# A change to a kernel

A Trainium2 kernel in raw Bass. Each change is traced through the code before it is run; then its result is given, and at the end why.

## The inputs

From the reference program:

~~~python
D_MODEL = 1024
BATCH = 1
SEQ = 512
DEPTH = 2
CHUNK = 64
N_MIXERS = 2
HEAD_SIZE = 64
N_HEADS = D_MODEL // HEAD_SIZE
D_FF = 4 * D_MODEL
CONV_WIDTH = 3
D_DECAY_LORA = 64
D_AAA_LORA = 64
D_MV_LORA = 32
D_GATE_LORA = 160
N_CONV_LAYERS = (DEPTH + 1) // 2
N_RWKV_LAYERS = DEPTH // 2
N_VRES = max(N_RWKV_LAYERS - 1, 0)
N_MOD = 6
NORM_EPS = 1e-6
GN_EPS = 64e-5
N_A_LAYERS = DEPTH // 2
N_B_LAYERS = DEPTH - N_A_LAYERS
GDN_HEADS = 8
GDN_DK = 128
GDN_DV = 128
GDN_KDIM = GDN_HEADS * GDN_DK
GDN_VDIM = GDN_HEADS * GDN_DV
QKV_DIM = 2 * GDN_KDIM + GDN_VDIM
GDN_PROJ_DIM = QKV_DIM + GDN_VDIM + 2 * GDN_HEADS
CONV_WIDTH_2 = 4
SB_HEADS = 8
SB_DH = D_MODEL // SB_HEADS
SB_DIM = SB_HEADS * SB_DH
Q_BLOCK = 128
D_FF_2 = -(-8 * D_MODEL // (3 * 256)) * 256
EPS = 1e-6
_drawn_inputs = setup_inputs
def setup_inputs(seed=0):
    out = dict(first_inputs(seed))
    for name, value in second_inputs(seed + 1).items():
        if name != "x":
            out[name + "_2"] = value
    return out
def setup_inputs(seed=0):
    import zlib
    import numpy as np
    out = dict(_drawn_inputs(seed))
    spreads = {}
    factors = {'rw_w1': 8.0,
     'rw_w2': 8.0,
     'rw_a0': 7.363,
     'rw_a1': 7.137,
     'rw_a2': 7.176,
     'rw_k_k': 2.97,
     'rw_ln_w': 7.011,
     'rw_ln_b': 8.0,
     'attn_norm_2': 5.245,
     'ffn_norm_2': 5.213,
     'gdn_o_gain_2': 8.0,
     'kv_norm_2': 24.507,
     'k_gain_2': 24.186,
     'sb_q_gain_2': 23.656}
    for name, (base, spread) in spreads.items():
        noise = np.random.default_rng([zlib.crc32(name.encode()), seed]).standard_normal(out[name].shape)
        drawn = base * np.exp(spread * noise) if base else spread * noise
        out[name] = __import__('jax').numpy.asarray(drawn.astype(out[name].dtype))
    for name, factor in factors.items():
        out[name] = (out[name] * factor).astype(out[name].dtype)
    return out
~~~

## The kernel

This version passes the check below. Parts that the changes do not touch are left out, as marked.

~~~python
from contextlib import ExitStack
import numpy as np
import concourse.bass as bass
from concourse import mybir
from concourse.alu_op_type import AluOpType as ALU
F32 = mybir.dt.float32
F32R = mybir.dt.float32r
ACT = mybir.ActivationFunctionType
SCRATCH = 4096
P = 128
T = 512
KT = 8
# ... lines 13 to 15 left out
    at = 0
# ... lines 17 to 51 left out
STREAM = {
    "cin": (12, 8, 256), "cout": (4, 8, 256), "m1": (32, 8, 256), "m2": (32, 16, 128),
    "lwa": (1, 8, 256), "lg": (1, 8, 160), "rkv": (12, 8, 256), "wo": (4, 8, 256),
    "gab": (1, 8, 128), "gin": (16, 8, 256), "gout": (4, 8, 256), "kv": (8, 8, 256), "sq": (4, 8, 256),
    "so": (4, 8, 256), "gu": (44, 8, 256), "dn": (32, 11, 128), "ada": (48, 4, 512),
}
def order():
    out = []
    def add(name, a, b):
        out.extend((name, i) for i in range(a, b))
# ... lines 62 to 68 left out
            add("dn", 16 * layer + 8 * g, 16 * layer + 8 * g + 8)
    add("cin", 0, 12)
    add("cout", 0, 4)
    mlp(0)
    for i in range(40):
        out.insert(2 * i + 1, ("ada", 8 + i))
    add("lwa", 0, 1)
    add("lg", 0, 1)
    add("rkv", 0, 12)
    add("wo", 0, 4)
    mlp(1)
    add("gab", 0, 1)
# ... lines 81 to 88 stand in the diff
class Tally:
    def __init__(self, handle):
        self.handle, self.n, self.value, self.final = handle, 0, {}, False
    def up(self, *step):
        self.n += 1
        if not self.final and step in self.value:
            raise ValueError(f"{self.handle.name} {step} counted twice")
        if self.final and self.value.get(step) != self.n:
            raise ValueError(f"{self.handle.name} {step} counted otherwise")
        self.value[step] = self.n
        return self.handle, 1
    def at(self, *step):
        return self.handle, (self.value[step] if self.final else 1)
# ... lines 102 to 124 left out
    def then_inc(self, sem, n):
        return self
# ... lines 127 to 133 left out
    def wait_ge(self, sem, value):
        pass
# ... lines 136 to 138 left out
    def wait_ge(self, sem, value):
        if self.reached.get(sem.name, 0) < value:
            self.reached[sem.name] = value
            self.e.wait_ge(sem, value)
# ... lines 143 to 160 left out
def build(nc, x, cols, tab, w, lo2, out):
    ctx = ExitStack()
    with ctx:
        at = [SCRATCH + 128]
# ... lines 165 to 172 left out
        HH = place("HH", [P, KT, T], F32R)
        HL = place("HL", [P, KT, T], F32R)
# ... lines 175 to 223 left out
        hi, half, out_act = tally("weight_high"), tally("input_high"), tally("out_activated")
# ... lines 225 to 228 left out
        scan_vec, gdn_vec, att_vec = tally("scan_vector"), tally("gdn_vector"), tally("att_vector")
        took, scaled = tally("input_read"), tally("weight_scaled")
# ... lines 231 to 233 left out
        number = {sched[pos]: j for j, pos in enumerate(chunk)}
        def shape(j):
            return STREAM[sched[chunk[j]][0]]
        def runs(name, a, n):
            return [number[name, i] for i in range(a, a + n)]
        J = {"conv_in": runs("cin", 0, 12), "conv_out": runs("cout", 0, 4), "r": runs("rkv", 0, 4),
             "k": runs("rkv", 4, 4), "v": runs("rkv", 8, 4), "wo": runs("wo", 0, 4), "ab": runs("gab", 0, 1),
             "gout": runs("gout", 0, 4), "kk": runs("kv", 0, 4), "vv": runs("kv", 4, 4), "qq": runs("sq", 0, 4),
             "so": runs("so", 0, 4), "lora": runs("lwa", 0, 1) + runs("lg", 0, 1)}
# ... lines 243 to 251 left out
        for tag, js in J.items():
            for n, j in enumerate(js):
# ... lines 254 to 256 left out
                elif tag == "vv":
                    spent[j] = ("vv", 4 * n + 3)
# ... lines 259 to 262 left out
            flush[key] = list(pending)
            for b in pending:
                sml.use(("mod", b), mod, b)
            pending.clear()
        def plan_upto(key, j):
            take[key] = []
            while j < len(chunk) and done[0] <= chunk[j]:
                name, i = sched[done[0]]
                take[key].append(done[0])
                done[0] += 1
                if name == "ada" and i % 2:
                    pending.append(i // 2)
# ... lines 275 to 281 stand in the diff
        turn = [sum(1 for p in range(pos) if p % 3 == pos % 3) for pos in range(len(sched))]
        def landed(pos):
            return s_st[pos % 3], 16 * (turn[pos] + 1)
        def sync_load(e, pos):
            name, i = sched[pos]
            _, kt, c = STREAM[name]
            if pos >= 3:
                before, b = sched[pos - 3]
                if before == "ada":
                    e.wait_ge(*ada.at(b, 3))
                else:
                    e.wait_ge(*lo.at(number[before, b]))
# ... lines 294 to 312 left out
        def scalar_take(e, key):
            for pos in take[key]:
                if sched[pos][0] != "ada":
                    scalar_high(e, number[sched[pos]])
        def vector_take(e, key):
            vector_columns(e, key)
            for pos in take[key]:
# ... lines 320 to 322 left out
                else:
                    if name == "lwa":
                        vector_scale(e, pos)
                    vector_low(e, number[sched[pos]])
# ... lines 327 to 422 left out
            e.tensor_tensor(v, g, g, ALU.mult).then_inc(*norm_vec.up("both", "g2"))
            e.wait_ge(*norm_vec.at("both", "g2"))
            e.tensor_scalar(v, v, 1e-6, None, ALU.add).then_inc(*norm_vec.up("both", "v"))
            yield
            e.wait_ge(*norm_act.at("both", "exp"))
            e.tensor_tensor(t, r, r, ALU.mult).then_inc(*norm_vec.up("both", "r2"))
            e.wait_ge(*norm_vec.at("both", "r2"))
            e.tensor_tensor(t, t, v, ALU.mult).then_inc(*norm_vec.up("both", "r"))
            e.wait_ge(*norm_vec.at("both", "r"))
            e.tensor_scalar(t, t, -0.5, 1.5, ALU.mult, ALU.add).then_inc(*norm_vec.up("both", "s"))
            e.wait_ge(*norm_vec.at("both", "s"))
            e.tensor_tensor(t, t, r, ALU.mult).then_inc(*norm_vec.up("both", "rstd"))
            e.wait_ge(*norm_vec.at("both", "rstd"))
            e.tensor_tensor(v, v, t, ALU.mult).then_inc(*norm_vec.up("both", "root"))
            e.tensor_tensor(r, g, CC[:, b:b + 8], ALU.mult).then_inc(*norm_vec.up("both", "gain"))
# ... lines 438 to 466 left out
        def scalar_rms(e, tag, eps=1e-6):
            e.table("natural_log_exp_and_others")
            e.wait_ge(*norm_mm.at(tag))
            scalar_rsqrt(e, RST[:, :], sml.tile(("rms", tag))[:, :], 1.0 / D, eps, norm_act, tag)
        def vector_rms(e, tag, eps=1e-6):
            e.wait_ge(*norm_act.at(tag, "exp"))
            if tag == "sb":
# ... lines 474 to 481 left out
        def vector_split(e, tag, gcol, bcol, of=None, ks=range(KT)):
            def low(k):
                e.wait_ge(*half.at(tag, k))
                t = tmp.tile(("split", tag, k))
                if bcol:
                    e.scalar_tensor_tensor(out=HL[:, k, :], in0=t, scalar=bcol(k), in1=HH[:, k, :].bitcast(F32),
                                           op0=ALU.add, op1=ALU.subtract).then_inc(*norm_vec.up(tag, "lo", k))
                else:
                    e.tensor_tensor(HL[:, k, :], t, HH[:, k, :].bitcast(F32),
# ... lines 491 to 501 left out
        def read(tag, last, k):
            return took.at(tag, k) if k < KT - 1 else mm.at(*last)
        def scalar_split(e, tag, bcol, free, of=None):
            if free and not of:
                e.wait_ge(*mm.at(*free))
            for k in range(KT):
                e.wait_ge(*norm_vec.at(tag, "t", k))
                if of:
                    e.wait_ge(*read(of, free, k))
                e.activation(HH[:, k, :], tmp.tile(("split", tag, k)), ACT.Identity,
                             bias=bcol(k) if bcol else 0.0).then_inc(*half.up(tag, k))
        def split_high(tag):
            return lambda k: half.at(tag, k)
        def split_low(tag):
            return lambda k: norm_vec.at(tag, "lo", k)
        def tensor_group(e, tag, n, group, k, H, L, high, low):
# ... lines 518 to 521 left out
            if k == 0:
                for m in group:
                    e.wait_ge(*big.free((tag, m)))
            if n == 0:
                e.wait_ge(*high(k))
            for m in group:
                ps, cs = big.tile((tag, m)), slice(P * (m - first), P * (m - first) + P)
                e.matmul(ps[:, :], wh[:, k, cs], H[:, k, :], start=(k == 0), stop=False)
                e.matmul(ps[:, :], wl[:, k, cs], H[:, k, :], start=False, stop=False)
            if n == 0:
                e.wait_ge(*low(k))
            for m in group:
                ps, cs = big.tile((tag, m)), slice(P * (m - first), P * (m - first) + P)
# ... lines 535 to 541 stand in the diff
                tensor_columns(e, ("take", j))
                _, kt, c = shape(j)
                e.wait_ge(*lo.at(j))
                tiles = [n * (c // P) + i for i in range(c // P)]
                for group in ([tiles] if n == 0 else [[m] for m in tiles]):
                    for k in range(0 if n else begun, kt):
                        if norm and n == 0 and k == kt - 1:
                            tensor_rms(e, norm)
                        tensor_group(e, tag, n, group, k, H, L, high, low)
                    if after and hooked:
                        for m in group:
                            after(m)
        def plan_residual(tag, squares):
# ... lines 555 to 561 left out
        def vector_residual(e, tag, gcol, layer, which, then=None):
            for m, ks in residual_turns(tag, then):
                if m % (8 // len(J[tag])) == 0:
                    vector_take(e, ("take", J[tag][m * len(J[tag]) // 8]))
                for k in ks[0]:
                    vector_low_input(e, then, k)
# ... lines 568 to 575 left out
                for k in ks[1]:
                    vector_low_input(e, then, k)
        def vector_low_input(e, tag, k):
            e.wait_ge(*half.at(tag, k))
            e.scalar_tensor_tensor(out=HL[:, k, :], in0=X[:, k, :], scalar=UNSCALED[tag](k),
                                   in1=HH[:, k, :].bitcast(F32), op0=ALU.mult,
                                   op1=ALU.subtract).then_inc(*norm_vec.up(tag, "lo", k))
        UNSCALED = {"ffn0": lambda k: col("ffn_norm", k), "ffn1": lambda k: col("ffn_norm", 8 + k),
                    "kv": lambda k: col("kv_norm", k), "attn1": lambda k: col("attn_norm", 8 + k)}
        def residual_turns(tag, then):
            for m in range(8):
                if not then:
                    yield m, ((), ())
                elif tag in ("gout", "so"):
# ... lines 590 to 592 left out
        def scalar_residual(e, tag, squares, then=None, before=None):
            for m, ks in residual_turns(tag, then):
                if m % (8 // len(J[tag])) == 0:
                    scalar_take(e, ("take", J[tag][m * len(J[tag]) // 8]))
                for k in ks[0]:
                    scalar_high_input(e, then, k, read(tag, (tag, 7), k))
# ... lines 599 to 604 left out
        def scalar_high_input(e, tag, k, free):
            e.wait_ge(*free)
            e.activation(HH[:, k, :], X[:, k, :], ACT.Identity, scale=UNSCALED[tag](k)).then_inc(*half.up(tag, k))
# ... lines 608 to 612 left out
        def plan_conv():
# ... lines 614 to 619 left out
            for n, j in enumerate(J["conv_in"]):
                plan_take(j)
                for m in (2 * n, 2 * n + 1):
                    if m % 6 in (0, 2):
                        big.use(("conv_in", m), out_act, "conv_in", m)
                        tmp.use(("gate", m), out_vec, "u", m + 1)
                    elif m % 6 in (1, 3):
# ... lines 627 to 631 left out
        def conv_high(k):
            return out_act.at("conv_hi", k)
        def conv_low(k):
            return out_vec.at("conv_lo", k)
        def tensor_conv(e):
# ... lines 637 to 639 left out
            tensor_dense(e, "conv_in", HH, HL, split_high("conv"), split_low("conv"))
            tensor_columns(e, ("need", "conv_out"))
            tensor_dense(e, "conv_out", GH, GL, conv_high, conv_low)
        def scalar_conv(e):
# ... lines 644 to 651 left out
            for n, j in enumerate(J["conv_in"]):
                scalar_take(e, ("take", j))
                for m in (2 * n, 2 * n + 1):
                    k = 2 * (m // 6) + m % 2
                    if m % 6 in (0, 2):
                        e.wait_ge(*mm.at("conv_in", m))
                        e.wait_ge(*tmp.free(("gate", m)))
                        e.activation(tmp.tile(("gate", m)), big.tile(("conv_in", m))[:, :],
                                     ACT.Copy).then_inc(*out_act.up("conv_in", m))
                    elif m % 6 in (4, 5):
                        e.wait_ge(*out_vec.at("y", m))
                        e.wait_ge(*mod_mm.at(1))
                        e.activation(GH[:, k, :], CV[:, m % 2, :], ACT.Identity).then_inc(*out_act.up("conv_hi", k))
            scalar_residual(e, "conv_out", "mlp0")
        def vector_conv(e):
# ... lines 667 to 694 left out
            for n, j in enumerate(J["conv_in"]):
                vector_take(e, ("take", j))
                for m in (2 * n, 2 * n + 1):
# ... lines 698 to 701 left out
                    if m % 6 in (1, 3):
                        e.wait_ge(*out_act.at("conv_in", m - 1))
# ... lines 704 to 718 left out
                    elif m % 6 in (4, 5):
# ... lines 720 to 722 left out
                        e.wait_ge(*out_act.at("conv_hi", k))
# ... lines 724 to 737 left out
        def plan_up(tag):
            for n, j in enumerate(J[tag]):
                plan_take(j)
                for m in (2 * n, 2 * n + 1):
                    big.use((tag, m), out_act, tag, "relu", m)
                    tmp.use((tag, m), out_vec, tag, m)
        def up_high(tag):
            return lambda k: out_act.at(tag, "high", k)
        def up_low(tag):
            return lambda k: out_vec.at(tag, k)
        def scalar_up(e, tag, before):
            for n, j in enumerate(J[tag]):
                scalar_take(e, ("take", j))
                for m in (2 * n, 2 * n + 1):
# ... lines 752 to 754 left out
                    e.activation(t, big.tile((tag, m))[:, :], ACT.Relu).then_inc(*out_act.up(tag, "relu", m))
                    e.wait_ge(*out_act.at(tag, "relu", m))
                    e.activation(t, t, ACT.Square).then_inc(*out_act.up(tag, "square", m))
                    e.wait_ge(*out_act.at(tag, "square", m))
                    e.wait_ge(*mm.at(*before))
                    e.activation(GH[:, m, :], t, ACT.Identity).then_inc(*out_act.up(tag, "high", m))
        def vector_up(e, tag):
            for n, j in enumerate(J[tag]):
                vector_take(e, ("take", j))
                for m in (2 * n, 2 * n + 1):
                    e.wait_ge(*out_act.at(tag, "high", m))
# ... lines 766 to 774 left out
        def tensor_mlp(e, a):
            tensor_columns(e, ("need", f"mlp{a}"))
            tensor_rms(e, f"mlp{a}")
            for g in range(2):
                tensor_dense(e, f"up{a}{g}", HH, HL, split_high(f"mlp{a}"), split_low(f"mlp{a}"))
# ... lines 780 to 806 left out
        def gate_high(tag):
            return lambda k: out_act.at(tag, "high", k)
        def gate_low(tag):
            return lambda k: out_vec.at(tag, "low", k)
        def scalar_gate(e, tag, before, norm):
            for n, j in enumerate(J[tag]):
                scalar_take(e, ("take", j))
                if n == 0 and norm:
                    scalar_rms(e, norm)
                t = tmp.tile((tag, n))
                e.wait_ge(*out_vec.at(tag, "scaled", n))
                e.activation(t, t, ACT.Silu).then_inc(*out_act.up(tag, "silu", n))
                e.wait_ge(*out_vec.at(tag, "value", n))
                e.wait_ge(*mm.at(*before))
                e.activation(GH[:, n, :], t, ACT.Identity).then_inc(*out_act.up(tag, "high", n))
        def vector_gate(e, tag, norm):
            for n, j in enumerate(J[tag]):
                vector_take(e, ("take", j))
                if n == 0 and norm:
                    vector_rms(e, norm)
                    e.wait_ge(*norm_vec.at(norm, "rstd"))
# ... lines 828 to 832 left out
                e.wait_ge(*out_act.at(tag, "silu", n))
# ... lines 834 to 838 left out
                e.wait_ge(*out_act.at(tag, "high", n))
# ... lines 840 to 846 left out
        def tensor_swiglu(e, a):
            for g in range(2):
                tensor_dense(e, f"gu{a}{g}", HH, HL, split_high(f"ffn{a}"), split_low(f"ffn{a}"),
                             norm=None if g else f"ffn{a}")
                tensor_dense(e, f"dn{a}{g}", GH, GL, gate_high(f"gu{a}{g}"), gate_low(f"gu{a}{g}"))
        def scalar_swiglu(e, a, before, squares, then):
            for g in range(2):
                scalar_gate(e, f"gu{a}{g}", (f"dn{a}0", 7) if g else before, None if g else f"ffn{a}")
                scalar_residual(e, f"dn{a}{g}", squares if g else None, then if g else None, (f"gu{a}1", 21))
        def vector_swiglu(e, a, then):
            for g in range(2):
                vector_gate(e, f"gu{a}{g}", None if g else f"ffn{a}")
                vector_residual(e, f"dn{a}{g}", None, 0, 0, then if g else None)
# ... lines 860 to 875 left out
        def plan_projections():
# ... lines 877 to 881 left out
            big.use(("lora", 0), out_act, "lora", 1)
            plan_mix("G")
            plan_take(J["lora"][1])
            big.use(("lora", 2), out_act, "lora", 2)
            big.use(("lora", 3), out_act, "lora", 3)
            for tag in "rkv":
                plan_mix(tag)
                for n, j in enumerate(J[tag]):
                    plan_take(j)
                    for m in (2 * n, 2 * n + 1):
                        big.use((tag, m), out_act, tag, m)
# ... lines 893 to 898 left out
        def tensor_lora(e):
# ... lines 900 to 904 left out
            for tag, c0 in (("h", 0), ("d", P)):
                for k in range(KT):
                    e.wait_ge(*norm_vec.at(tag, "lo", k))
                    for part, (a, b) in enumerate(((wh, HH), (wl, HH), (wh, HL))):
# ... lines 909 to 913 left out
                    else:
                        o.then_inc(*took.up(tag, k))
# ... lines 916 to 921 left out
            for k in range(KT):
                e.wait_ge(*half.at("mixG", k))
                for i, c0 in ((2, 0), (3, 32)):
                    ps = big.tile(("lora", i))
                    e.matmul(ps[:, :], wh[:, k, c0:c0 + P], HH[:, k, :], start=(k == 0), stop=False)
                    e.matmul(ps[:, :], wl[:, k, c0:c0 + P], HH[:, k, :], start=False, stop=False)
                e.wait_ge(*norm_vec.at("mixG", "lo", k))
                for i, c0 in ((2, 0), (3, 32)):
                    o = e.matmul(big.tile(("lora", i))[:, :], wh[:, k, c0:c0 + P], HL[:, k, :], start=False,
# ... lines 931 to 933 left out
                if k < KT - 1:
                    o.then_inc(*took.up("G", k))
        def tensor_projections(e):
# ... lines 937 to 941 left out
            for tag in "rkv":
                tensor_dense(e, tag, HH, HL, split_high("mix" + tag), split_low("mix" + tag),
                             lambda m: next(pre) if 1 < m < 2 + AHEAD else None, tag == "v")
            return {("pre", 0): pre}
        def scalar_lora(e, i):
# ... lines 947 to 949 left out
            e.activation(into[r0:r1, :], big.tile((run, bank))[r0:r1, :], fn).then_inc(*out_act.up("lora", i))
        def scalar_projections(e):
# ... lines 952 to 954 left out
            for k in range(KT):
# ... lines 956 to 958 left out
                e.activation(HH[:, k, :], tmp.tile(("ht", k)), ACT.Identity,
                             bias=modcol(1, 0, k)).then_inc(*half.up("h", k))
            for k in range(KT):
                e.wait_ge(*scan_pool.at("diff", k))
                e.wait_ge(*took.at("h", k))
                e.activation(HH[:, k, :], VV[:, k, :], ACT.Identity).then_inc(*half.up("d", k))
# ... lines 965 to 972 left out
            for tag, then in (("r", "k"), ("k", "v"), ("v", None)):
                for n, j in enumerate(J[tag]):
                    scalar_take(e, ("take", j))
                    for m in (2 * n, 2 * n + 1):
# ... lines 977 to 979 left out
                        e.activation(KEPT[tag][:, m, :], big.tile((tag, m))[:, :],
                                     ACT.Copy).then_inc(*out_act.up(tag, m))
# ... lines 982 to 984 left out
        def vector_mix(e, tag, n):
            def low(k):
                e.wait_ge(*half.at("mix" + tag, k))
                e.tensor_tensor(HL[:, k, :], tmp.tile(("split", "mix" + tag, k)), HH[:, k, :].bitcast(F32),
# ... lines 989 to 998 left out
        def vector_projections(e):
# ... lines 1000 to 1003 left out
            def low(k):
                e.wait_ge(*half.at("h", k))
                e.tensor_tensor(HL[:, k, :], HT[:, k, 1:T + 1], HH[:, k, :].bitcast(F32),
# ... lines 1007 to 1014 left out
            for k in range(KT):
                e.wait_ge(*half.at("d", k))
                e.tensor_tensor(HL[:, k, :], VV[:, k, :], HH[:, k, :].bitcast(F32),
# ... lines 1018 to 1042 left out
        st0, j0 = wo0 % 3, number["wo", 0] % 3
# ... lines 1044 to 1179 left out
        def tensor_pre(e, m):
# ... lines 1181 to 1183 left out
            e.wait_ge(*out_act.at("lora", 3))
# ... lines 1185 to 1229 left out
                o = e.matmul(prep_b.tile(("at", m))[rows(hh), 64 * c:64 * c + 64], RI[b][rows(hh), c, 128:192],
                             tb("idk", rows(hh)), start=True, stop=True)
# ... lines 1232 to 1296 left out
            e.activation(RH[b][:, :, 64:128], h64(prep_b.tile(("at", m))[:, :]),
                         ACT.Copy).then_inc(*scan_act.up("at", m))
# ... lines 1299 to 1313 left out
        def vector_pre(e, m):
# ... lines 1315 to 1319 left out
            e.wait_ge(*out_act.at("k", m))
            e.tensor_scalar(T6, KK[:, m, :], col("k_k", m), None, ALU.mult).then_inc(*scan_vec.up("kk", m))
# ... lines 1322 to 1376 left out
            e.tensor_tensor(TT[b][:, :, :], BG[b][:, :, 128:192], over(tb2("up"), 8),
                            ALU.mult).then_inc(*scan_vec.up("t00", m))
# ... lines 1379 to 1387 left out
        def pool_pre(e, m):
# ... lines 1389 to 1395 left out
            e.wait_ge(*scan_vec.at("kk", m))
            e.tensor_tensor(BP[:, :], T6, T5, ALU.mult).then_inc(*scan_pool.up("b0", m))
            e.wait_ge(*scan_act.at("em", m))
            e.wait_ge(*out_act.at("r", m))
# ... lines 1400 to 1546 left out
        def scalar_post(e, m):
# ... lines 1548 to 1565 left out
            e.activation(HH[:, m, :], KK[:, m, :], ACT.Identity).then_inc(*scan_act.up("high", m))
            yield
        def vector_post(e, m):
# ... lines 1569 to 1614 left out
            e.tensor_tensor(HL[:, m, :], y, HH[:, m, :].bitcast(F32), ALU.subtract).then_inc(*scan_vec.up("low", m))
            yield
        def tensor_wo(e, n):
# ... lines 1618 to 1620 left out
            for k in range(3):
                tensor_group(e, "wo", 0, [0, 1], k, HH, HL, scan_high, scan_low)
            yield
            for k in range(3, 7):
                tensor_group(e, "wo", 0, [0, 1], k, HH, HL, scan_high, scan_low)
# ... lines 1626 to 1644 left out
        def tensor_rwkv(e):
            begun = tensor_projections(e)
            e.wait_ge(*out_act.at("v", 7))
# ... lines 1648 to 1650 left out
            tensor_dense(e, "wo", HH, HL, scan_high, scan_low, begun=7)
# ... lines 1652 to 1657 left out
        def vector_rwkv(e):
            begun = vector_projections(e)
            e.wait_ge(*mm.at("v", 7))
            e.wait_ge(*out_act.at("v", 7))
# ... lines 1662 to 1666 left out
        def pool_rwkv(e):
# ... lines 1668 to 1678 left out
            e.wait_ge(*out_act.at("v", 7))
# ... lines 1680 to 1695 left out
        SETS = []
# ... lines 1697 to 1722 left out
        def gdn_order():
            ahead_ = [("project", h) for h in range(8) for _ in range(GDN_PROJECT)]
            out, ahead_ = ahead_[:24], ahead_[24:]
            for h in range(9):
                for i in range(GDN_FRONT):
# ... lines 1728 to 1737 left out
                    if h == 8:
                        if i % 2 == 0 and i < 14:
                            out.append(("split", i // 2))
                        if i % 2 and i > 6:
                            out.append(("gout", 0))
# ... lines 1743 to 1751 left out
        def plan_weights(h, n):
# ... lines 1753 to 1756 left out
            due.extend((number[sched[pos]], part) for pos in take["take", j] for part in range(2))
# ... lines 1758 to 1818 left out
        def plan_gdn():
# ... lines 1820 to 1829 left out
            in_turn(GDN, {"project": plan_project, "head": plan_head, "low": plan_low, "split": no_steps,
                          "take": plan_weights_late, "gout": plan_gout})
            plan_settle("gdn", len(due))
            plan_residual("gout", "ffn0")
        def tensor_project(e, h):
            for n, j in enumerate(J[f"gin{h}"]):
# ... lines 1836 to 1838 left out
                for r in (2 * n, 2 * n + 1):
# ... lines 1840 to 1842 left out
                    for k in range(KT):
                        e.wait_ge(*norm_vec.at("attn0", "lo", k))
                        for part, (a, b) in enumerate(((wh, HH), (wl, HH), (wh, HL))):
# ... lines 1846 to 1890 left out
        def tensor_sums(e, h, r):
            sq = SETS[h % 2][("e", "w")[r]]
            e.wait_ge(*gdn_b.free(("sums", h)))
            e.wait_ge(*gdn_act.at("square", h, r))
            for c2 in range(4):
                o = e.matmul(gdn_b.tile(("sums", h))[:, 4 * r + c2:4 * r + c2 + 1], sq[:, P * c2:P * c2 + P],
# ... lines 1897 to 2029 left out
        def scalar_head(e, h):
# ... lines 2031 to 2051 left out
            e.activation(tiny(h, 3), tiny(h, 1), ACT.Ln).then_inc(*gdn_act.up("norm", h, "ln"))
            e.wait_ge(*gdn_act.at("norm", h, "ln"))
            e.activation(tiny(h, 3), tiny(h, 3), ACT.Exp, scale=-0.5).then_inc(*gdn_act.up("norm", h, "exp"))
# ... lines 2055 to 2094 left out
        def vector_head(e, h):
# ... lines 2096 to 2138 left out
            e.wait_ge(*gdn_act.at("norm", h, "exp"))
            newton(e, nk, nk2, sk, "norm", h)
            e.wait_ge(*gdn_vec.at("norm", h, "rstd"))
# ... lines 2142 to 2149 left out
            e.tensor_tensor(TTh[:, :, :], AL[:, :, 64:128], bc(tg2("up")), ALU.mult).then_inc(*gdn_vec.up("t00", h))
# ... lines 2151 to 2235 left out
        def tensor_gout(e):
            e.wait_ge(*lo.at(J["gout"][0]))
            e.wait_ge(*gdn_act.at("raw", 7, 3))
            for k in range(7):
                tensor_group(e, "gout", 0, [0, 1], k, HH, HL, out_high, out_low)
                yield
        def tensor_gdn(e):
            project = tensor_project(e, 0)
            tensor_rms(e, "attn0", EX)
            tensor_dense(e, "ab", HH, HL, split_high("attn0"), split_low("attn0"))
# ... lines 2246 to 2262 left out
            in_turn(GDN[24:], {"project": lambda h: tensor_project(e, h), "head": lambda h: tensor_head(e, h),
                               "low": no_steps, "split": no_steps, "gout": lambda _: tensor_gout(e),
                               "take": lambda key: tensor_weights(e, key)},
                    {("project", 0): project})
            tensor_dense(e, "gout", HH, HL, out_high, out_low, begun=7)
        def scalar_out(e, k):
            e.wait_ge(*mm.at("gin7", 3))
            e.wait_ge(*gdn_vec.at("of", k))
            e.activation(HH[:, k, :], OF[:, k, :], ACT.Identity).then_inc(*half.up("o", k))
            yield
        def scalar_gdn(e):
# ... lines 2274 to 2295 left out
            in_turn(GDN[24:], {"project": lambda h: scalar_project(e, h), "head": lambda h: scalar_head(e, h),
                               "low": no_steps, "split": lambda k: scalar_out(e, k), "gout": no_steps,
                               "take": lambda key: scalar_weights(e, key)},
                    {("project", 0): project})
            scalar_residual(e, "gout", "ffn0", "ffn0")
        def vector_out(e, k):
            e.wait_ge(*half.at("o", k))
            e.tensor_tensor(HL[:, k, :], OF[:, k, :], HH[:, k, :].bitcast(F32),
                            ALU.subtract).then_inc(*norm_vec.up("o", "lo", k))
            yield
        def vector_gdn(e):
# ... lines 2307 to 2341 left out
            in_turn(GDN[24:], {"project": lambda h: vector_project(e, h), "head": lambda h: vector_head(e, h),
                               "low": lambda key: vector_late(e, key), "split": lambda k: vector_out(e, k),
                               "take": lambda key: vector_weights(e, key), "gout": no_steps},
                    {("project", 0): project})
            vector_settle(e, "gdn")
            vector_residual(e, "gout", None, 0, 0, "ffn0")
        def pool_gdn(e):
# ... lines 2349 to 2353 left out
            in_turn(GDN, {"project": no_steps, "head": lambda h: pool_head(e, h), "low": no_steps,
                          "split": no_steps, "gout": no_steps, "take": no_steps})
# ... lines 2356 to 2359 left out
        SQ = place("SQ", [P, 2, T], F32, ar_at + 49152)
        LFT = [place(f"LF{b}", [P, 1280], F32, (w_at, ar_at + 49152)[b % 2] + 5120 * (b // 2)) for b in range(4)]
        ZST = [place(f"ZS{b}", [P, T], F32, (w_at, ar_at + 49152)[b % 2] + 10240 + 2048 * (b // 2)) for b in range(4)]
        ATT = [place(f"AT{b}", [P, T], F32, (w_at, ar_at + 49152)[b % 2] + 14336 + 2048 * (b // 2)) for b in range(4)]
        NORMED = {"kk": (KS, "k_gain"), "qq": (QS, "q_gain")}
        SCALE = P ** -0.5
        OFF = (0, 512, 896, 1152)
        score_b, rest_b, out_b = Ring(PS[0:2]), Ring(PS[2:4]), Ring(PS[4:8])
        ATTEND = [(h + i, j) for h in (0, 4) for j in (3, 2, 1, 0) for i in range(4)]
        def unit(t):
            return [ATTEND[t]] if 0 <= t < len(ATTEND) else []
        RCOL = MOD[:, 0:4]
# ... lines 2372 to 2384 stand in the diff
                    out_b.use(("o", h), att_vec, "low", h)
                score_b.use(("z", h, j), att_act, "abs", h, j)
# ... lines 2387 to 2392 stand in the diff
                for i in range(4 * n, 4 * n + 4):
                    big.use(("vv", i), out_act, "vv", i)
                    if i == 0:
# ... lines 2396 to 2403 stand in the diff
        def tensor_norm(e, tag, m):
            e.wait_ge(*att_act.at(tag, "square", m))
            e.wait_ge(*sml.free((tag, m)))
            e.matmul(sml.tile((tag, m))[:, :], tb("ones"), SQ[:, m % 2, :], start=True,
                     stop=True).then_inc(*att_mm.up(tag, m))
        def scalar_norm(e, tag, m):
            e.table("natural_log_exp_and_others")
            into, s = SQ[:, m % 2, :], tmp.tile((tag, m))
            e.wait_ge(*att_vec.at(tag, m, "sum"))
            e.activation(into, s, ACT.Ln).then_inc(*att_act.up(tag, m, "ln"))
            e.wait_ge(*att_act.at(tag, m, "ln"))
            e.activation(into, into, ACT.Exp, scale=-0.5).then_inc(*att_act.up(tag, m, "exp"))
        def vector_norm_sum(e, tag, m):
            e.wait_ge(*att_mm.at(tag, m))
            e.wait_ge(*tmp.free((tag, m)))
            e.scalar_tensor_tensor(out=tmp.tile((tag, m)), in0=sml.tile((tag, m))[:, :], scalar=1.0 / P, in1=EX[:, :],
                                   op0=ALU.mult, op1=ALU.add).then_inc(*att_vec.up(tag, m, "sum"))
        def vector_norm(e, tag, m):
            into, rstd, s = NORMED[tag][0], SQ[:, m % 2, :], tmp.tile((tag, m))
            e.wait_ge(*att_act.at(tag, m, "exp"))
            e.tensor_tensor(s, s, rstd, ALU.mult).then_inc(*att_vec.up(tag, m, "r"))
            e.wait_ge(*att_vec.at(tag, m, "r"))
            e.scalar_tensor_tensor(out=s, in0=s, scalar=-0.5, in1=rstd, op0=ALU.mult,
                                   op1=ALU.mult).then_inc(*att_vec.up(tag, m, "s"))
            e.wait_ge(*att_vec.at(tag, m, "s"))
            e.scalar_tensor_tensor(out=rstd, in0=s, scalar=1.5, in1=rstd, op0=ALU.add,
                                   op1=ALU.mult).then_inc(*att_vec.up(tag, m, "rstd"))
            e.wait_ge(*att_vec.at(tag, m, "rstd"))
            e.tensor_tensor(into[:, m, :], into[:, m, :], rstd, ALU.mult).then_inc(*att_vec.up(tag, "normed", m))
        def scalar_normed(e, tag):
# ... lines 2434 to 2476 stand in the diff
                for h, j in unit(t - 1):
                    w_ = T - P * j
                    pr = rest_b.tile(("rest", h, j))
                    e.wait_ge(*rest_b.free(("rest", h, j)))
                    e.wait_ge(*att_vec.at("fail", h, j))
                    for j2 in range(j, 4):
                        w2 = T - P * j2
                        o = e.matmul(pr[:, w_ - w2:w_], tb("tri" if j2 == j else "ones"),
                                     LFT[h % 4][:, OFF[j2]:OFF[j2] + w2], start=(j2 == j), stop=(j2 == 3))
                    o.then_inc(*att_mm.up("rest", h, j))
# ... lines 2487 to 2493 stand in the diff
                    e.activation(Aw, Aw, ACT.Exp).then_inc(*att_act.up("exp", h, j))
                for h, j in unit(t):
                    w_ = T - P * j
                    L, Z = LFT[h % 4][:, OFF[j]:OFF[j] + w_], ZST[h % 4][:, 0:w_]
                    ps = score_b.tile(("z", h, j))
                    e.wait_ge(*att_mm.at("z", h, j))
                    if j < 3:
                        e.wait_ge(*att_vec.at("log", h, j + 1))
                    elif h > 3:
                        e.wait_ge(*att_vec.at("log", h - 4, 0))
                    e.activation(Z, ps[:, 0:w_], ACT.Identity, scale=SCALE).then_inc(*att_act.up("z", h, j))
                    if h > 3:
# ... lines 2506 to 2511 left out
                for h, j in unit(t - 5):
                    if j == 0:
                        e.wait_ge(*att_mm.at("o", h, 0))
                        e.activation(HH[:, h, :], out_b.tile(("o", h))[:, :], ACT.Copy).then_inc(*att_act.up("high", h))
        def vector_attend(e):
            for t in range(len(ATTEND) + 6):
                for h, j in unit(t - 1):
# ... lines 2519 to 2521 left out
                    e.scalar_tensor_tensor(out=L, in0=Z, scalar=0.0, in1=L, op0=ALU.max,
                                           op1=ALU.add).then_inc(*att_vec.up("softplus", h, j))
                    e.wait_ge(*att_vec.at("softplus", h, j))
                    e.tensor_tensor(L[:, 0:P], L[:, 0:P], tb("sup"), ALU.mult).then_inc(*att_vec.up("fail", h, j))
                    e.tensor_tensor(Z[:, 0:P], Z[:, 0:P], tb("sup"), ALU.mult).then_inc(*att_vec.up("masked", h, j))
                for h, j in unit(t - 2):
                    w_ = T - P * j
                    e.wait_ge(*att_mm.at("rest", h, j))
                    e.wait_ge(*att_vec.at("masked", h, j))
                    if j < 3:
                        e.wait_ge(*att_mm.at("o", h, j + 1))
                    elif h > 3:
                        e.wait_ge(*att_mm.at("o", h - 4, 0))
                    e.scalar_tensor_tensor(out=ATT[h % 4][:, 0:w_], in0=rest_b.tile(("rest", h, j))[:, 0:w_],
                                           scalar=-1.0, in1=ZST[h % 4][:, 0:w_], op0=ALU.mult,
                                           op1=ALU.add).then_inc(*att_vec.up("log", h, j))
                for h, j in unit(t - 3):
                    Aw = ATT[h % 4][:, 0:P]
                    e.wait_ge(*att_act.at("exp", h, j))
                    e.tensor_tensor(Aw, Aw, tb("sup"), ALU.mult).then_inc(*att_vec.up("weight", h, j))
                for h, j in unit(t - 6):
                    if j == 0:
                        e.wait_ge(*att_act.at("high", h))
                        e.tensor_tensor(HL[:, h, :], out_b.tile(("o", h))[:, :], HH[:, h, :].bitcast(F32),
                                        ALU.subtract).then_inc(*att_vec.up("low", h))
        def attended_high(k):
            return att_act.at("high", k)
# ... lines 2549 to 2556 stand in the diff
                for i in range(4 * n, 4 * n + 4):
                    ps, ts = big.tile(("vv", i)), slice(P * (i % 4), P * (i % 4) + P)
                    e.wait_ge(*big.free(("vv", i)))
                    if i == 0:
                        e.wait_ge(*norm_vec.at("sb", "rstd"))
                        e.wait_ge(*sml.free(("rcol",)))
                        for q in range(4):
                            o = e.matmul(sml.tile(("rcol",))[:, q:q + 1], RST[:, P * q:P * q + P], tb("ident")[:, 0:1],
                                         start=True, stop=True)
                        o.then_inc(*att_mm.up("rcol"))
                    if i == 1:
                        tensor_norm(e, "kk", 7)
                    for k in range(KT):
# ... lines 2570 to 2605 stand in the diff
                if n == 0:
                    e.wait_ge(*att_mm.at("rcol"))
# ... lines 2608 to 2618 stand in the diff
        def pool_sb(e):
            pool_squares(e, "ffn1")
        plan_conv()
        plan_mlp(0, "rwkv")
        plan_rwkv(plan_projections())
        plan_mlp(1, "final")
        plan_gdn()
        plan_swiglu(0, "sb")
        plan_sb()
        plan_swiglu(1, None)
        def tensor_program(e):
            tensor_conv(e)
            tensor_mlp(e, 0)
            tensor_rwkv(e)
            tensor_mlp(e, 1)
            tensor_gdn(e)
            tensor_swiglu(e, 0)
            tensor_sb(e)
            tensor_swiglu(e, 1)
        def scalar_program(e):
            e.dma_start(X[:, :, :], x).then_inc(s_x, 16)
            e.dma_start(TB[:, :], tab[:, 0:NMAIN]).then_inc(s_tab, 16)
            for k in (2, 3, 5):
                load_first(e, k)
            scalar_conv(e)
            scalar_mlp(e, 0, ("conv_out", 7), "rwkv")
# ... lines 2645 to 2651 stand in the diff
            vector_conv(e)
            vector_mlp(e, 0)
# ... lines 2654 to 2660 stand in the diff
            pool_conv(e)
            pool_squares(e, "rwkv")
            pool_rwkv(e)
            pool_squares(e, "final")
            pool_gdn(e)
            pool_squares(e, "sb")
            pool_sb(e)
        def sync_program(e):
            e.dma_start(CC[:, :], cols).then_inc(s_cols, 16)
            for k in (0, 1):
                load_first(e, k)
            for pos in range(len(sched)):
# ... lines 2673 to 2685 left out
                if sched[pos] == ("so", 2):
                    e.wait_ge(*att_vec.at("low", 7))
# ... lines 2688 to 2714 left out
def layout(inputs):
# ... lines 2716 to 2758 left out
    w = {
# ... lines 2760 to 2764 left out
        "gab": chunks(gab, 128), "gin": chunks(np.concatenate(heads, axis=1)), "gout": chunks(g["gdn_w_out_2"][0]),
        "kv": chunks(g["w_kv_2"]), "sq": chunks(g["sb_w_q_2"][0]), "so": chunks(g["sb_w_out_2"][0]),
# ... lines 2767 to 2785 left out
~~~

## The check

Each version is built for the chip and then run in the instruction-level simulator with its race detector on. The run must end, and the outputs must be finite and agree with the reference within bounds. A version can fail by a data race, a semaphore race, a deadlock, NaN or inf, wrong values, a read of memory that it has not written, or a refusal by the build. The simulator fills memory that was never written with NaN and refuses most reads of bytes that still belong to an earlier tile. The race detector takes semaphore waits and drains, with what follows from them, as order. Queue order serves between TensorE's matmuls and transposes, except in the row-tile case below; on another engine it does not order a compute instruction's write after an earlier compute instruction's read, whatever the distance. It also counts as data races, when nothing orders them, two engines on one PSUM bank and 32-partition quadrant, reads included; two matmuls from different row tiles of one tiling mode into one bank and quadrant; and two Pool instructions in which different Q7 cores both read or both write the same 16 partitions, the cores being counted from each operand's start partition. A wait on an engine's compute instruction covers its earlier compute instructions. Most reads of SBUF or PSUM bytes last written under another tensor's name are refused, padding included.

## Change 1, to the kernel above

~~~diff
--- before.py
+++ after.py
@@ -81,8 +81,8 @@
     add("gin", 0, 16)
     add("gout", 0, 4)
     ffn(0)
+    add("sq", 0, 4)
     add("kv", 0, 8)
-    add("sq", 0, 4)
     add("so", 0, 4)
     ffn(1)
     return out
@@ -275,7 +275,7 @@
         def plan_take(j):
             plan_columns(("take", j))
             stop = number["rkv", 11] if j <= number["rkv", 11] else len(chunk)
-            if number["sq", 0] <= j <= number["sq", 3]:
+            if number["kv", 4] <= j <= number["kv", 7]:
                 stop = number["so", 1]
             plan_upto(("take", j), min(j + 2, stop))
         big, sml, tmp = Ring(PS[0:4]), Ring(PS[4:8]), Ring([TMP[:, 0, :], TMP[:, 1, :]])
@@ -535,7 +535,7 @@
                 o = e.matmul(ps[:, :], wh[:, k, cs], L[:, k, :], start=False, stop=(k == kt - 1))
                 if k == kt - 1:
                     o.then_inc(*mm.up(tag, m))
-                elif tag in ("r", "k", "gout", "so") and m == 7:
+                elif tag in ("r", "k", "gout", "so", "qq") and m == 7:
                     o.then_inc(*took.up(tag, k))
         def tensor_dense(e, tag, H, L, high, low, after=None, hooked=True, begun=0, norm=None):
             for n, j in enumerate(J[tag]):
@@ -2372,13 +2372,15 @@
         def plan_norm(tag, m):
             sml.use((tag, m), att_vec, tag, m, "sum")
             tmp.use((tag, m), att_vec, tag, m, "rstd")
+        def normed_ahead(tag, m):
+            return [(tag, m - 1)] if m else [("qq", 7)] if tag == "kk" else []
         def plan_normed(tag):
             for n, j in enumerate(J[tag]):
                 plan_take(j)
                 for m in (2 * n, 2 * n + 1):
                     big.use((tag, m), att_vec, tag, "gain", m)
-                    if m:
-                        plan_norm(tag, m - 1)
+                    for t, i in normed_ahead(tag, m):
+                        plan_norm(t, i)
         def plan_attend():
             for h, j in ATTEND:
                 if j == 3:
@@ -2387,6 +2389,7 @@
                 rest_b.use(("rest", h, j), att_vec, "log", h, j)
         def plan_sb():
             plan_rms("sb")
+            plan_normed("qq")
             plan_normed("kk")
             for n, j in enumerate(J["vv"]):
                 plan_take(j)
@@ -2396,8 +2399,6 @@
                         sml.use(("rcol",), att_vec, "rcol")
                     if i == 1:
                         plan_norm("kk", 7)
-            plan_normed("qq")
-            plan_norm("qq", 7)
             plan_upto("attend", number["so", 1])
             plan_attend()
             plan_residual("so", "ffn1")
@@ -2434,43 +2435,49 @@
             for n, j in enumerate(J[tag]):
                 scalar_take(e, ("take", j))
                 for m in (2 * n, 2 * n + 1):
-                    if m == 1 and tag == "kk":
-                        scalar_rms(e, "sb")
-                    if m:
-                        scalar_norm(e, tag, m - 1)
+                    if m == 7 and tag == "qq":
+                        for k in range(KT):
+                            scalar_high_input(e, "kv", k, read("qq", ("qq", 7), k))
                     e.wait_ge(*mm.at(tag, m))
                     if m > 1:
                         e.wait_ge(*att_vec.at(tag, "normed", m - 2))
-                    elif tag == "qq":
-                        e.wait_ge(*att_vec.at("kk", "normed", 6 + m))
+                    elif tag == "kk":
+                        e.wait_ge(*att_vec.at("qq", "normed", 6 + m))
                     e.activation(SQ[:, m % 2, :], big.tile((tag, m))[:, :],
                                  ACT.Square).then_inc(*att_act.up(tag, "square", m))
+                    if m == 1 and tag == "qq":
+                        scalar_rms(e, "sb")
+                    for t, i in normed_ahead(tag, m):
+                        scalar_norm(e, t, i)
         def vector_normed(e, tag):
             into, gain = NORMED[tag]
             for n, j in enumerate(J[tag]):
                 vector_take(e, ("take", j))
                 for m in (2 * n, 2 * n + 1):
-                    if m == 1 and tag == "kk":
+                    if m == 1 and tag == "qq":
                         vector_rms(e, "sb")
                         e.wait_ge(*norm_vec.at("sb", "eps"))
-                    if m:
-                        vector_norm_sum(e, tag, m - 1)
-                        vector_norm(e, tag, m - 1)
+                    if m == 7 and tag == "qq":
+                        for k in range(KT):
+                            vector_low_input(e, "kv", k)
+                    for t, i in normed_ahead(tag, m):
+                        vector_norm_sum(e, t, i)
+                        vector_norm(e, t, i)
                     e.wait_ge(*att_act.at(tag, "square", m))
                     e.tensor_scalar(into[:, m, :], big.tile((tag, m))[:, :], col(gain), None,
                                     ALU.mult).then_inc(*att_vec.up(tag, "gain", m))
         def tensor_attend(e):
+            e.wait_ge(*out_act.at("vv", 15))
             for t in range(-1, len(ATTEND) + 4):
                 for h, j in unit(t + 1):
                     if j == 3:
-                        e.wait_ge(*att_vec.at("qq", "normed", h))
+                        e.wait_ge(*att_vec.at("kk", "normed", h))
                     e.wait_ge(*score_b.free(("z", h, j)))
                     e.matmul(score_b.tile(("z", h, j))[:, 0:T - P * j], KS[:, h, P * j:P * j + P], QS[:, h, P * j:T],
                              start=True, stop=True).then_inc(*att_mm.up("z", h, j))
                 for h, j in unit(t - 4):
                     e.wait_ge(*att_vec.at("weight", h, j))
                     if j == 3:
-                        e.wait_ge(*out_act.at("vv", 15))
                         e.wait_ge(*out_b.free(("o", h)))
                     e.matmul(out_b.tile(("o", h))[:, P * j:T], VT[:, j, P * h:P * h + P], ATT[h % 4][:, 0:T - P * j],
                              start=(j == 3), stop=(j == 0), skip_group_check=True).then_inc(*att_mm.up("o", h, j))
@@ -2487,7 +2494,7 @@
         def scalar_attend(e):
             for t in range(len(ATTEND) + 5):
                 if t == 1:
-                    e.wait_ge(*att_vec.at("qq", "normed", 7))
+                    e.wait_ge(*att_vec.at("kk", "normed", 7))
                 for h, j in unit(t - 3):
                     Aw = ATT[h % 4][:, 0:T - P * j]
                     e.wait_ge(*att_vec.at("log", h, j))
@@ -2549,8 +2556,13 @@
         def attended_low(k):
             return att_vec.at("low", k)
         def tensor_sb(e):
-            tensor_dense(e, "kk", HH, HL, split_high("kv"), split_low("kv"),
-                         lambda m: tensor_norm(e, "kk", m - 1) if m else None, norm="sb")
+            def normed(tag):
+                def after(m):
+                    for t, i in normed_ahead(tag, m):
+                        tensor_norm(e, t, i)
+                return after
+            tensor_dense(e, "qq", HH, HL, split_high("attn1"), split_low("attn1"), normed("qq"), norm="sb")
+            tensor_dense(e, "kk", HH, HL, split_high("kv"), split_low("kv"), normed("kk"))
             for n, j in enumerate(J["vv"]):
                 wh, wl = halves(j)
                 e.wait_ge(*lo.at(j))
@@ -2570,36 +2582,28 @@
                         for part, (a, b) in enumerate(((wh, HH), (wh, HL), (wl, HH))):
                             o = e.matmul(ps[:, 0:256], b[:, k, ts], a[:, k, :], start=(k == 0 and part == 0),
                                          stop=(k == KT - 1 and part == 2))
-                        if i == 15 and k < KT - 1:
-                            o.then_inc(*took.up("vv", k))
                     o.then_inc(*mm.up("vv", i))
-            tensor_dense(e, "qq", HH, HL, split_high("attn1"), split_low("attn1"),
-                         lambda m: tensor_norm(e, "qq", m - 1) if m else None)
-            tensor_norm(e, "qq", 7)
             tensor_attend(e)
             tensor_dense(e, "so", HH, HL, attended_high, attended_low)
         def scalar_sb(e):
+            scalar_normed(e, "qq")
             scalar_normed(e, "kk")
             for n, j in enumerate(J["vv"]):
                 scalar_take(e, ("take", j))
                 for i in range(4 * n, 4 * n + 4):
                     if i == 1:
                         scalar_norm(e, "kk", 7)
-                    if i == 15:
-                        for k in range(KT):
-                            scalar_high_input(e, "attn1", k, read("vv", ("vv", 15), k))
                     e.wait_ge(*mm.at("vv", i))
                     e.wait_ge(*att_vec.at("rcol"))
                     e.activation(VT[:, i % 4, 256 * n:256 * n + 256], big.tile(("vv", i))[:, 0:256], ACT.Identity,
                                  scale=RCOL[:, i % 4:i % 4 + 1]).then_inc(*out_act.up("vv", i))
-            scalar_normed(e, "qq")
-            scalar_norm(e, "qq", 7)
             scalar_take(e, "attend")
             e.table("natural_log_exp_and_others")
             e.wait_ge(*lo.at(number["so", 1]))
             scalar_attend(e)
             scalar_residual(e, "so", "ffn1", "ffn1")
         def vector_sb(e):
+            vector_normed(e, "qq")
             vector_normed(e, "kk")
             for n, j in enumerate(J["vv"]):
                 vector_take(e, ("take", j))
@@ -2608,11 +2612,6 @@
                     e.tensor_copy(RCOL, sml.tile(("rcol",))[:, 0:4]).then_inc(*att_vec.up("rcol"))
                     vector_norm_sum(e, "kk", 7)
                     vector_norm(e, "kk", 7)
-            for k in range(KT):
-                vector_low_input(e, "attn1", k)
-            vector_normed(e, "qq")
-            vector_norm_sum(e, "qq", 7)
-            vector_norm(e, "qq", 7)
             vector_take(e, "attend")
             vector_attend(e)
             vector_residual(e, "so", None, 0, 0, "ffn1")
@@ -2645,7 +2644,7 @@
             scalar_rwkv(e)
             scalar_mlp(e, 1, ("wo", 7), "final")
             scalar_gdn(e)
-            scalar_swiglu(e, 0, ("gout", 7), "sb", "kv")
+            scalar_swiglu(e, 0, ("gout", 7), "sb", "attn1")
             scalar_sb(e)
             scalar_swiglu(e, 1, ("so", 7), None, None)
         def vector_program(e):
@@ -2654,7 +2653,7 @@
             vector_rwkv(e)
             vector_mlp(e, 1)
             vector_gdn(e)
-            vector_swiglu(e, 0, "kv")
+            vector_swiglu(e, 0, "attn1")
             vector_sb(e)
             vector_swiglu(e, 1, None)
         def pool_program(e):
~~~

### Trace

1. The hunks in order.
 - order(): "sq" now precedes "kv" in the weight stream.
 - plan_take: the stop at ("so", 1) now applies to kv 4..7 instead of sq 0..3.
 - tensor_group: tag "qq" at m = 7 now counts `took`.
 - normed_ahead is new and drives plan_normed. plan_sb plans qq, kk, vv, so the `big`, `sml` and `tmp` rings see a new order.
 - scalar_normed and vector_normed: the rms of "sb" moves to qq m = 1. The kv split moves to qq m = 7. The square goes before the scalar norm steps.
 - tensor_attend, scalar_attend: the vv 15 wait moves to the start, and the normed waits name kk.
 - tensor_sb, scalar_sb, vector_sb: qq comes first, `took` of vv is removed, and the tail norm of qq moves to kk m = 0.
 - The swiglu calls pass "attn1" instead of "kv".

2. Weight order. Twelve chunks sit before "so" as before, so so 0 and so 1 keep their numbers, and slots j % 3 are unchanged. At kv 7, `min(j + 2, stop)` is so 1. At kv 6 it is so 0. That is the shape sq 3 and sq 2 had, so the "attend" take is empty in both versions. At qq n = 3 the take brings kk chunk 1, whose slot held qq chunk 2, spent at tile 5, which TensorE has passed without needing this take. At vv n = 3 the slot of so 1 held vv chunk 2, spent at vv 11. No circle arises here.

3. Does qq get its inputs? `scalar_swiglu(e, 0, ("gout", 7), "sb", "attn1")` and the vector call pass one tag, UNSCALED has "attn1", and tensor_dense for qq waits on split_high("attn1") and split_low("attn1"). Producers and waits agree. The inner lines of the residual functions are left out, but the tag is a plain argument in the printed ones.

4. HH overwrite. At qq m = 7 ScalarE runs `scalar_high_input(e, "kv", k, read("qq", ("qq", 7), k))`: took for k = 0..6, mm of qq 7 for k = 7. Tile 7 lies in n = 3, where groups are single, so it is the last reader of each k. The increment sits on the matmul with `L[:, k, :]`, the last of three, so both HH[k] and HL[k] are finished. vector_low_input waits only on half, which follows that took, so HL[k] is free too. PE matmuls complete in program order, as the Trainium skill says of TensorE, so earlier tiles are covered.

5. Could that block hang? For tile 7 TensorE needs big.free (qq 3's gain, slot 3) and, before it, after(6) = norm of qq 5, needing square 5. ScalarE has issued square 6 before m = 7. Then ScalarE performs the kv split, waits mm qq 7, squares 7, and norms qq 6. VectorE at m = 7 performs the eight lows, then the sum of qq 6, which needs TensorE's after(7); that call needs only square 6 and an sml slot. Everything advances.

6. First trips. TensorE handles tiles 0 and 1 as one group, with tensor_rms at k = 7. ScalarE squares 0 into SQ[0], then at m = 1 squares 1 into SQ[1], then runs scalar_rms. VectorE gains 0, then waits in vector_rms for exp of "sb". Does square 1 need VectorE? For qq with m <= 1 there is no normed wait, so no. Is SQ[1] free earlier than before? mm of qq 1 follows tensor_rms and every earlier matmul in PE order; the old first square had the same predecessors for SQ[0]. EX comes from vector_rms, and `norm_vec.at("sb", "eps")` stands before the sum of qq 0.

7. Middle and boundary trips for SQ. Square m waits normed m - 2, which VectorE gives at iteration m - 1. At kk 0, square into SQ[0] waits qq normed 6 (given at qq m = 7). Square kk 1 waits qq normed 7, given at kk m = 0. That in turn needs the exp of qq 7, which ScalarE issues right after square kk 0, and TensorE's norm of qq 7 in after(0). TensorE reaches after(0) once kk 0 and 1 are done, needing qq 4 and qq 5 gains and the kv split, all earlier. The cycle closes nowhere.

8. Ring order. Plan: sml takes rms, qq 0..6, qq 7, kk 0..6, rcol, kk 7; TensorE issues exactly that sequence, and tmp follows the same tags. big is qq 0..7, kk 0..7, vv 0..15, so kk 0 reuses slot 0 after gain qq 4, and vv 0 after gain kk 4. rcol's sml slot needs kk 3's sum, long done. Scalar vv 0 waits rcol, which VectorE copies after finishing kk 7; kk 7's gain needs square 7, already issued.

9. Do vv's reads survive the removed split? HH and HL hold kv until attention. `HH[:, h, :]` is next written after att_mm "o", which follows every vv matmul on PE; HL follows att_act "high". The dropped `took` of vv had only the removed split as its printed reader.

10. Attention's PSUM. score_b and rest_b start fresh on PS[0:4]. The last users are vv 12..15, read by ScalarE, and `e.wait_ge(*out_act.at("vv", 15))` now precedes all scores; earlier vector gains are behind vv's big.free. Without its move, scores would have met ScalarE's reads, so the move is needed and sufficient. out_b on PS[4:8] first writes after att_vec "weight", issued after the last sml reads on VectorE.

11. Attention's SBUF. QS needs qq normed h; kk normed h is later on VectorE, and a wait covers earlier instructions. LFT[1] and SQ share ar_at + 49152: ScalarE first writes there at t = 1, after `att_vec.at("kk", "normed", 7)`, the last SQ use. LFT[0] in the weight area is written after att_mm z and behind `e.wait_ge(*lo.at(number["so", 1]))`. VectorE's QS writes come earlier than before, but KS, QS and VT all live together in attention, so they are distinct. The first QS write follows mm of qq 0, which is behind the dn reads. Their placement lines are left out.

12. Values. qq and kk both take EX, col(gain) and the same norm steps; vv still uses RCOL from RST. Only order changed.

13. Weighing: the riskiest new access is ScalarE's kv write into HH during tile qq 7, closed by `read("qq", ("qq", 7), k)` with the added "qq" in the took list. The next is PSUM reuse at attention, closed by the moved vv 15 wait. No fault is found; the forecast is a pass, with some doubt left to unseen lines.

Verdict before the run: it passes the check (chance of passing: 85 in 100).

### Result

The version passed the check.

## Why change 1 passed

A near version failed with a data race:

~~~text
PsumBankConflict: PSUM bank conflict (core 0): PE WRITE(ps0) and the earlier Activation READ(ps0) both use PSUM bank 0, partitions 0-31, and nothing orders them: the earlier instruction is Activation instruction #1008 and engine PE is only synchronized with Activation instructions through #1006.
Prior Instruction I-2944 : ACT Activation wait:S[dense_summed]>=293 out=[dt.float32@VT_127_set+768:[[4096, 128], [1, 256]]] in=[dt.float32@ps0_set:[[512, 128], [1, 256]], 0, dt.float32@MOD_59_set:[[96, 128], [1, 1]], 0] func=ActivationFunctionType.Identity  update:S[out_activated]++1
[cut]
~~~

From that version to this one:

~~~diff
--- before.py
+++ after.py
@@ -2468,4 +2468,5 @@
                                     ALU.mult).then_inc(*att_vec.up(tag, "gain", m))
         def tensor_attend(e):
+            e.wait_ge(*out_act.at("vv", 15))
             for t in range(-1, len(ATTEND) + 4):
                 for h, j in unit(t + 1):
@@ -2478,5 +2479,4 @@
                     e.wait_ge(*att_vec.at("weight", h, j))
                     if j == 3:
-                        e.wait_ge(*out_act.at("vv", 15))
                         e.wait_ge(*out_b.free(("o", h)))
                     e.matmul(out_b.tile(("o", h))[:, P * j:T], VT[:, j, P * h:P * h + P], ATT[h % 4][:, 0:T - P * j],
~~~

The weakest place is the hand-over of banks from `vv` to attention. `score_b` and `rest_b` take `PS[0:4]`, the banks of the `big` ring, and a new ring knows nothing of the old ring's last readers. Those are ScalarE's activations of `vv` 12 to 15.

Before the change, `qq` stood between: its tiles 0 to 3 waited in `big.free` for exactly those reads. With `qq` first, the scores follow `vv` directly. Their wait `att_vec.at("kk", "normed", h)` reaches ScalarE no further than its steps for `kk` `h`, at most `kk` 7, before `vv` 12. TensorE's last `big.free`, for `vv` 15, likely covers `vv` 11.

The near version kept `out_act.at("vv", 15)` inside `unit(t - 4)`, after several scores had been issued. Its message shows the read of `ps0` into `VT` at +768, which is `VT[:, 0, 768:1024]`, so `vv` 12; PE is synchronized only through #1006, the read is #1008. The PE write is not identified; it is likely the first score, head 0, `j` = 3. Moving the wait ahead of the loop orders all four reads before any score.

The deciding rule is in the message and in the Trainium skill's PSUM page: two engines on one bank and quadrant need a semaphore between them. A run of either version on the chip: not run.

The trace in hindsight. The forecast was right. Step 10 decided it: it named `vv` 12 to 15 as the last users of `PS[0:4]` and said that without the move "scores would have met ScalarE's reads", which the near version's run confirms.

Step 11 is false in "ScalarE first writes there at t = 1": at t = 1 the unit is (1, 3), whose slice of `LFT[1]` starts at `OFF[3]` = 1152, byte 4608, past the 4096 bytes of `SQ`. The first overlap is (1, 2) at t = 5, bytes 3584 to 4608, still behind the same wait.

Step 8 is false in "`tmp` follows the same tags": `rcol` uses only `sml`. Its "after finishing `kk` 7" holds only of the gain of `kk` 7: in `vector_sb` the copy into `RCOL` stands before the sum and norm of `kk` 7, whose steps on ScalarE come after `vv` 0.

The pass settles, for the simulator, step 11's doubt over left-out placements.

To carry over. When a stage is moved from between two users of the same PSUM banks, check which waits in that stage carried the first user's last reads, and that a wait that covers those reads now stands before the second user's first write, not merely before its first use of the result.
